# A change to a kernel

A Trainium2 kernel in Tile. Each change is traced through the code before it is run; then its result is given, and at the end why.

## The inputs

From the reference program:

~~~python
D_MODEL = 1024
BATCH = 1
SEQ = 1024
DEPTH = 1
CHUNK = 64
N_META = 16
META_PAD = CHUNK - N_META
A_HEADS = 6
A_DK = 64
A_DV = 64
A_WIDTH = A_HEADS * A_DV
B_HEADS = 6
B_HEADDIM = 64
B_WIDTH = B_HEADS * B_HEADDIM
B_GROUPS = 2
B_DSTATE = 128
B_CONV = 4
B_CONV_DIM = B_WIDTH + 2 * B_GROUPS * B_DSTATE
C_GROUPS = 16
C_GROUP_CH = 16
C_WIDTH = C_GROUPS * C_GROUP_CH
C_STATE = 64
D_MIX = A_WIDTH + B_WIDTH + C_WIDTH
D_FF = 4 * D_MODEL
SPLITS = (A_WIDTH, A_WIDTH, A_WIDTH, A_WIDTH, B_WIDTH, B_CONV_DIM, B_HEADS, C_WIDTH)
D_IN = sum(SPLITS)
ALPHA = (2 * DEPTH) ** 0.25
BETA = (8 * DEPTH) ** -0.25
LN_EPS = 1e-5
RMS_EPS = 1e-6
S5_MAX_RE = -1e-4
kernel_name = 'hybrid_hgrn2_ssd_s5_deepnorm'
_first_inputs = setup_inputs
_narrow_inputs = setup_inputs
~~~

The reference program's inputs, by name, type and shape:

~~~text
x: float32 [1, 1024, 1024]
meta_tokens: float32 [16, 1024]
w_in: float32 [1, 1024, 3078]
hgrn_lb_logits: float32 [1, 384]
hgrn_norm_w: float32 [1, 64]
m2_conv_w: float32 [1, 4, 896]
m2_conv_b: float32 [1, 896]
m2_dt_bias: float32 [1, 6]
m2_a_log: float32 [1, 6]
m2_d: float32 [1, 6]
m2_norm_w: float32 [1, 384]
s5_a_re: float32 [1, 16, 64]
s5_a_im: float32 [1, 16, 64]
s5_log_dt: float32 [1, 16]
s5_b_re: float32 [1, 16, 64, 16]
s5_b_im: float32 [1, 16, 64, 16]
s5_c_re: float32 [1, 16, 16, 64]
s5_c_im: float32 [1, 16, 16, 64]
s5_d: float32 [1, 256]
s5_glu_w: float32 [1, 256, 256]
s5_glu_b: float32 [1, 256]
w_out: float32 [1, 1024, 1024]
ln1_g: float32 [1, 1024]
ln1_b: float32 [1, 1024]
w_mlp_in: float32 [1, 1024, 4096]
w_mlp_out: float32 [1, 4096, 1024]
ln2_g: float32 [1, 1024]
ln2_b: float32 [1, 1024]
~~~

## The kernel

This version passes the check below. Parts that the changes do not touch are left out, as marked.

~~~python
from contextlib import ExitStack
import concourse.bass as bass
import concourse.tile as tile
from concourse import mybir
from concourse._compat import with_exitstack
F32 = mybir.dt.float32
F32R = mybir.dt.float32r
I32 = mybir.dt.int32
AF = mybir.ActivationFunctionType
ALU = mybir.AluOpType
AX = mybir.AxisListType
PSUM = bass.MemoryType.PSUM
DRAM = bass.MemoryType.DRAM
D = 1024
SEQ = 1024
META = 16
T = SEQ + META
KD = D // 128
DFF = 4096
# ... lines 20 to 23 left out
NCH = SEQ // 128
SL = 8
SJ = T // SL
# ... lines 27 to 43 left out
    for _ in range(3):
# ... lines 45 to 52 left out
def tile_trunk(ctx, tc, xT, x_tok, w_vdt, w_ch, w_out, w_mi, w_mo, glu_w, pack, kconst,
               ln_gb, out, dbg=None):
    nc = tc.nc
    V, S, G, PE = nc.vector, nc.scalar, nc.gpsimd, nc.tensor
    dbg = dbg or {}
    def dump(name, ap):
        if name in dbg:
            nc.sync.dma_start(out=dbg[name], in_=ap)
    def tt(e, out, a, b, op):
        e.tensor_tensor(out=out, in0=a, in1=b, op=op)
    def mul(e, out, a, b):
        e.tensor_tensor(out=out, in0=a, in1=b, op=ALU.mult)
    def add(e, out, a, b):
        e.tensor_tensor(out=out, in0=a, in1=b, op=ALU.add)
# ... lines 67 to 69 left out
        V.scalar_tensor_tensor(out=out, in0=a, scalar=s, in1=b, op0=op0, op1=op1)
# ... lines 71 to 75 left out
    def split(hi, lo, src, ehi="act"):
        if ehi == "act":
            S.copy(hi, src)
        else:
            V.tensor_copy(hi, src)
        sub(V, lo, src, hi.bitcast(F32))
    def mm3(out, wh, wl, xh, xl, start, stop):
        PE.matmul(out, wh, xh, start=start, stop=False)
        PE.matmul(out, wh, xl, start=False, stop=False)
        PE.matmul(out, wl, xh, start=False, stop=stop)
    const = ctx.enter_context(tc.tile_pool(name="const", bufs=1))
    small = ctx.enter_context(tc.tile_pool(name="small", bufs=2))
    dram = ctx.enter_context(tc.tile_pool(name="dram", bufs=1, space=DRAM))
    pk = const.tile([128, NPACK], F32, name="pk")
    kc = const.tile([128, 834], F32, name="kc")
    def pc(name, *dims):
        o, w = POFF[name]
        a = pk[:, o:o + w]
        if dims:
            a = a.rearrange("p (a b) -> p a b", a=dims[0])
        return a
    ident = kc[:, 0:128]
    tri_le = kc[:, 128:256]
# ... lines 99 to 103 left out
    def rsqrt(out, x, n):
# ... lines 105 to 108 left out
        ts(V, i.bitcast(I32), x.bitcast(I32), 1, op0=ALU.logical_shift_right)
        ts(V, out.bitcast(I32), i.bitcast(I32), -1.0, float(0x5F3759DF), ALU.mult, ALU.add)
        ts(V, h, x, -0.5)
        for _ in range(3):
# ... lines 113 to 115 left out
    def load_h(src):
        raw = wpool.tile([128, 512], F32, tag="raw", name="raw", bufs=4)
        nc.sync.dma_start(out=raw, in_=src)
        hi = wpool.tile([128, 512], F32R, tag="hi", name="hi")
        lo = wpool.tile([128, 512], F32R, tag="lo", name="lo")
        split(hi, lo, raw)
        return hi, lo
    def load_w(src):
        return [load_h(src[:, 512 * j:512 * j + 512]) for j in range(2)]
    def kslices(w):
        return [[p.rearrange("p (k m) -> p k m", k=4)[:, k] for p in h] for h in w for k in range(4)]
    wctx = ExitStack()
    wpool = wctx.enter_context(tc.tile_pool(name="w", bufs=4))
    xs_ctx = ExitStack()
    xpool = xs_ctx.enter_context(tc.tile_pool(name="x", bufs=1))
    xh = xpool.tile([128, KD, T], F32R, name="xh")
    xl = xpool.tile([128, KD, T], F32R, name="xl")
    hg = ExitStack()
    hpool = hg.enter_context(tc.tile_pool(name="hg", bufs=1, side="right", reuse_waits="tile"))
    zf = hpool.tile([128, 3, T], F32, name="zf")
    qr = hpool.tile([128, 3, T], F32, name="qr")
    vt = [hpool.tile([128, 384], F32, name=f"v{t}") for t in range(NCH + 1)]
    mb_small = const.tile([128, 9, 6], F32, name="dtraw")
# ... lines 139 to 144 stand in the diff
    wv = st0.enter_context(tc.tile_pool(name="wv", bufs=1, side="right"))
    wvh = wv.tile([128, KD, 390], F32R, name="wvh")
    wvl = wv.tile([128, KD, 390], F32R, name="wvl")
    ps0 = st0.enter_context(tc.tile_pool(name="ps0", bufs=8, space=PSUM))
    pv = {t: ps0.tile([128, 512], F32, tag="pv", name="pv") for t in range(1, 9)}
    for k in range(KD):
        wr = wv.tile([128, 390], F32, tag="wvr", name="wvr", bufs=2)
        nc.sync.dma_start(out=wr, in_=w_vdt[:, k, :])
        xr = wv.tile([128, T], F32, tag="xr", name="xr", bufs=2)
# ... lines 154 to 157 left out
        split(wvh[:, k], wvl[:, k], wr)
        split(xh[:, k], xl[:, k], xr)
        for t in range(1, 9):
            c0, n = tok(t)
            mm3(pv[t][:, 0:390], xh[:, k, c0:c0 + n], xl[:, k, c0:c0 + n],
                wvh[:, k], wvl[:, k], k == 0, k == KD - 1)
    for t in range(1, 9):
        S.copy(vt[t], pv[t][:, 0:384])
        V.tensor_copy(mb_small[:, t, :], pv[t][:, 384:390])
    p0 = ps0.tile([128, 512], F32, tag="pv", name="pv")
    for k in range(KD):
        mm3(p0[0:META, 0:390], xh[:, k, 0:META], xl[:, k, 0:META], wvh[:, k], wvl[:, k],
            k == 0, k == KD - 1)
    S.copy(vt[0][0:META], p0[0:META, 0:384])
    V.tensor_copy(mb_small[0:META, 0, :], p0[0:META, 384:390])
    st0.close()
    psG = ctx.enter_context(tc.tile_pool(name="psG", bufs=3, space=PSUM, reuse_waits="tile"))
    psM = ctx.enter_context(tc.tile_pool(name="psM", bufs=1, space=PSUM, reuse_waits="tile"))
    def pg():
        return psG.tile([128, 512], F32, tag="g", name="pg")
    def pm(tag, bufs):
        return psM.tile([128, 512], F32, tag=tag, name="pm_" + tag, bufs=bufs)
# ... lines 180 to 185 left out
    def gemm_ch(j, blocks, evac):
        w = kslices(load_w(w_ch[j]))
        for c0, n in blocks:
            ps = pg()
            for k in range(KD):
                mm3(ps[:, :n], w[k][0], w[k][1], xh[:, k, c0:c0 + n], xl[:, k, c0:c0 + n],
                    k == 0, k == KD - 1)
            evac(ps[:, :n], c0, n)
    u_d = dram.tile([2, 128, SL, SJ], F32, name="u_d")
    y_d = dram.tile([2, 128, SL, SJ], F32, name="y_d")
    mixA_d = dram.tile([128, 3, SEQ], F32, name="mixA_d")
    mixC_d = dram.tile([128, 2, SEQ], F32, name="mixC_d")
    def exp_small(out, x):
        k = spool.tile([128, 8], F32, name="ex_k", tag="ex_k")
        r = spool.tile([128, 8], F32, name="ex_r", tag="ex_r")
# ... lines 201 to 208 left out
        ts(V, out, out, 1.0, op0=ALU.add)
# ... lines 210 to 212 left out
    def s5_params():
        n8 = lambda nm: spool.tile([128, 8], F32, name=nm)
        are, aim, ldt = pc("are"), pc("aim"), pc("ldt")
        lre, dt, xr, ang = n8("lre"), n8("s5dt"), n8("xr5"), n8("ang")
        mag, th, om, em1 = n8("mag"), n8("th5"), n8("om5"), n8("em1")
        kq, r, s2, sn, cm1, cs = n8("kq"), n8("r5"), n8("s2"), n8("sn"), n8("cm1"), n8("cs")
        lr, li, nr, den, sre, sim, t0 = n8("lr"), n8("li"), n8("nr"), n8("den"), n8("sre"), n8("sim"), n8("t05")
        ts(V, lre, are, S5_MAX_RE, op0=ALU.min)
# ... lines 221 to 224 left out
        S.activation(out=th, in_=xr, func=AF.Tanh, scale=0.5)
# ... lines 226 to 235 left out
        S.activation(out=s2, in_=r, func=AF.Sin, scale=0.5)
        S.activation(out=sn, in_=r, func=AF.Sin)
        stt(cm1, s2, -2.0, s2, ALU.mult, ALU.mult)
        ts(V, cs, cm1, 1.0, op0=ALU.add)
# ... lines 240 to 270 left out
    def bc(a, shape, axes):
        for ax in axes:
            a = a.unsqueeze(ax)
        return a.to_broadcast(shape)
    S5T = {}
    def s5_small():
        cs, sn, mag, lr, li, sre, sim = s5_params()
        tmp = [spool.tile([128, 128], F32, name=f"cts{i}") for i in range(2)]
        sh = [128, 8, 16]
# ... lines 280 to 306 left out
    def s5_tables(ct):
# ... lines 308 to 316 left out
        while m < SJ:
            n = min(m, SJ - m)
            shp = [128, 4, n]
            cmul(V, er[:, :, m + 1:m + n + 1], ei[:, :, m + 1:m + n + 1], er[:, :, 1:n + 1], ei[:, :, 1:n + 1],
                 er[:, :, m:m + 1].to_broadcast(shp), ei[:, :, m:m + 1].to_broadcast(shp), [4, n], tg)
# ... lines 322 to 324 left out
        wt = spool.tile([128, 2, 4, 8, 16], F32, tag="bufA", name="wt")
        cmul(V, wt[:, 0], wt[:, 1], bc(S5T["bbr"][:, i4], sh4, [2]), bc(S5T["bbi"][:, i4], sh4, [2]),
             bc(pwr[:, :, 0:8], sh4, [3]), bc(pwi[:, :, 0:8], sh4, [3]), [4, 8, 16], tg)
        sh5 = [128, 4, 9, 16]
        cpr = spool.tile(sh5, F32, tag="cpr", name="cpr")
        cpn = spool.tile(sh5, F32, tag="cpn", name="cpn")
        cre, cim, ncr = pc("cre", 8)[:, i4], pc("cim", 8)[:, i4], S5T["ncr"][:, i4]
        cmul(V, cpr, None, bc(cre, sh5, [2]), bc(cim, sh5, [2]), bc(pwr, sh5, [3]), bc(pwi, sh5, [3]), [4, 9, 16], tg)
        cmul(V, cpn, None, bc(ncr, sh5, [2]), bc(cim, sh5, [2]), bc(pwi, sh5, [3]), bc(pwr, sh5, [3]), [4, 9, 16], tg)
        return dict(er=er, ei=ei, cpr=cpr, cpn=cpn, wt=wt)
    def s5_weights(ct, K):
        wt, cpr, cpn = K["wt"], K["cpr"], K["cpn"]
        W = spool.tile([128, 4, 2, 128], F32, tag="W5", name="W5")
        for i2 in range(2):
            ps = p_tr()
            for a in range(2):
                for ri in range(2):
                    o = (a * 2 + ri) * 128
                    PE.transpose(ps[:, o:o + 128], wt[:, ri, 2 * i2 + a].rearrange("p s c -> p (s c)"), ident)
            S.copy(W[:, 2 * i2:2 * i2 + 2].rearrange("p a r n -> p (a r n)"), ps)
        Tz = spool.tile([128, 8, 128], F32, tag="Tz", name="Tz")
        for g2 in range(2):
            KS = spool.tile([16, 4, 240], F32, tag="bufC", name="KS")
            V.memset(KS[:, :, 0:112], 0.0)
            ps = p_o()
            q0 = 64 * g2
            for i in range(4):
                for n, (l, r) in enumerate(((S5T["bbr"], cpr), (S5T["bbi"], cpn))):
                    PE.matmul(ps[0:16, i * 128:(i + 1) * 128], l[q0:q0 + 64, 4 * ct + i, :],
                              r[q0:q0 + 64, i, 0:8, :].rearrange("p s c -> p (s c)"),
# ... lines 355 to 369 stand in the diff
        ta = spool.tile([128, 2, 4, SJ], F32, tag="bufA", name="ta5")
        tb = spool.tile([128, 2, 4, SJ], F32, tag="bufC", name="tb5")
        for i in range(4):
            ps = p_sc()
            for ri in range(2):
                for g2 in range(2):
                    PE.matmul(ps[64 * g2:64 * g2 + 64, ri * SJ:(ri + 1) * SJ],
                              W[:, i, ri, 64 * g2:64 * g2 + 64], U[:, 2 * i + g2, :],
                              start=True, stop=True, skip_group_check=True)
            v = ps[:, 0:2 * SJ].rearrange("p (r j) -> p r j", r=2)
            sh = [128, 2, SJ]
            mul(V, ta[:, :, i], v, bc(er[:, i, 1:SJ + 1], sh, [1]))
            mul(V, tb[:, :, i], v, bc(ei[:, i, 1:SJ + 1], sh, [1]))
# ... lines 383 to 385 left out
        for ri in range(2):
            for i in range(4):
                V.tensor_tensor_scan(out=z[:, ri, i], data0=S5T["rho"][:, 4 * ct + i:4 * ct + i + 1].to_broadcast([128, SJ]),
# ... lines 389 to 392 left out
        tg = [spool.tile([128, 576], F32, tag=f"ctg{i}", name=f"ctg{i}") for i in range(2)]
        cmul(V, X[:, 0, :, 1:SJ], X[:, 1, :, 1:SJ], z[:, 0, :, 0:n], z[:, 1, :, 0:n],
             er[:, :, 1:SJ], ei[:, :, 1:SJ], [4, n], tg)
        Y = spool.tile([128, 8, SJ], F32, tag="bufC", name="Y5")
        for gs in ((0, 2, 4), (1, 3, 5), (6,), (7,)):
            ps = p_o()
            for a, g in enumerate(gs):
                i, q0 = g // 2, 64 * (g % 2)
                o = ps[:, a * SJ:(a + 1) * SJ]
                PE.matmul(o, K["Tz"][:, g, :], U[:, g, :], start=True, stop=False, skip_group_check=True)
                for ri, nm in enumerate(("cpr", "cpn")):
                    PE.matmul(o, K[nm][q0:q0 + 64, i, 1:9, :].rearrange("p s c -> p (s c)"),
                              X[q0:q0 + 64, ri, i, :], start=False, stop=(ri == 1), skip_group_check=True)
# ... lines 406 to 416 stand in the diff
        ts(V, p, p, 0.044715, 1.0, ALU.mult, ALU.add)
        mul(V, p, p, y)
        S.activation(out=p, in_=p, func=AF.Tanh, scale=GELU_C)
        stt(y, p, 1.0, y, ALU.add, ALU.mult)
# ... lines 421 to 427 stand in the diff
                ps = p_o()
                js = slice(2 + 64 * tb, 2 + 64 * tb + 64)
                pv_ = ps.rearrange("p (t j) -> p t j", t=SL)
                for ci in range(2):
                    PE.matmul(pv_, gw[:, ci, 128 * co:128 * co + 128], g2[ci][:, :, js],
                              start=(ci == 0), stop=(ci == 1))
                sg = sp2.tile([128, 512], F32, tag="glus", name="glus")
# ... lines 435 to 441 stand in the diff
            S.copy(dst[:, c0:c0 + n], ps)
        return f
    def ev_u(uch):
        def f(ps, c0, n):
            j0, nj = c0 // SL, n // SL
            S.copy(uch[:, :, j0:j0 + nj], ps.rearrange("p (j s) -> p s j", s=SL))
        return f
    sp2 = s5.enter_context(tc.tile_pool(name="s5b", bufs=1, side="right", reuse_waits="tile"))
    s5_small()
    K5 = s5_tables(0)
    Us = []
    for ct in range(2):
        uch = sp2.tile([128, SL, SJ], F32, tag="uch", name="uch")
        gemm_ch(ct, TB3, ev_u(uch))
        if ct == 0:
            s5_weights(0, K5)
            U = s5_in(0, uch)
            y0 = lambda: s5_half(0, K5, U)
    gemm_ch(2, TB3, ev_to(zf[:, 0]))
    g2 = [y0()]
    gemm_ch(3, TB3, ev_to(zf[:, 1]))
    K5 = s5_tables(1)
    s5_weights(1, K5)
    U = s5_in(1, uch)
    gemm_ch(4, TB3, ev_to(zf[:, 2]))
    g2.append(s5_half(1, K5, U))
    for ct in range(3):
        gemm_ch(5 + ct, TB2, ev_to(qr[:, ct]))
    s5_glu(g2)
# ... lines 471 to 477 stand in the diff
        lbl = pc("lbl")
        mx = const.tile([128, 3], F32, name="lbmx")
        ex = const.tile([128, 3], F32, name="lbex")
# ... lines 481 to 483 left out
        S.activation(out=ex, in_=ex, func=AF.Exp)
# ... lines 485 to 489 left out
    St = hw.tile([128, 3, 64], F32, name="St")
    HB = []
    for i in range(2):
        hb = dict(A=hw.tile([128, 3, 2, 128], F32, name=f"A{i}"), B=hw.tile([128, 3, 128], F32, name=f"B{i}"),
                  QK=hw.tile([128, 3, 128], F32, name=f"QK{i}"), P=hw.tile([128, 6, 128], F32, name=f"P{i}"),
                  F={h: hw.tile([128, 3, 128 // h], F32, name=f"F{h}_{i}") for h in (1, 2, 4, 8, 16, 32, 64, 128)})
        G.memset(hb["A"][0:64, :, 1, :], 0.0)
        G.memset(hb["A"][64:128, :, 0, :], 0.0)
        G.memset(hb["P"], 0.0)
        HB.append(hb)
    hms = slice(0, 64), slice(64, 128)
    def hg_gates(hb, c0, n):
        z = zf[:, :, c0:c0 + n]
        s1 = hw.tile([128, 3, 128], F32, tag="sg1", name="sg1", bufs=2)
        s2 = hw.tile([128, 3, 128], F32, tag="sg2", name="sg2", bufs=2)
        S.activation(out=s1[:, :, :n], in_=z, func=AF.Sigmoid)
        S.activation(out=s2[:, :, :n], in_=z, func=AF.Sigmoid, scale=-1.0)
        for ct in range(3):
            stt(hb["F"][1][:, ct, :n], s2[:, ct, :n], lb[:, ct:ct + 1], s1[:, ct, :n], ALU.mult, ALU.add)
            ts(G, hb["B"][:, ct, :n], s2[:, ct, :n], oml[:, ct:ct + 1], 0.0, ALU.mult, ALU.add)
    def hg_decay(hb, h, n, with_a):
# ... lines 511 to 513 left out
        if with_a:
            for hh, e in ((1, G), (0, V)):
                Av = hb["A"][hms[hh], :, hh, :n].rearrange("p c (b two l) -> p c b two l", two=2, l=h)[:, :, :, 1, :]
                mul(e, Av, Av, F[hms[hh], :, :, 0:1].to_broadcast([64, 3, nb, h]))
        mul(V, Bv[:, :, :, 0, :], Bv[:, :, :, 0, :], F[:, :, :, 1:2].to_broadcast([128, 3, nb, h]))
        mul(V, hb["F"][2 * h][:, :, :nb], F[:, :, :, 0], F[:, :, :, 1])
    def hg_keys(hb, n):
        ps = p_tr()
        for ct in range(3):
# ... lines 523 to 527 left out
        ps = p_tr()
        for ct in range(3):
# ... lines 530 to 540 left out
        ps = hg_state_mm(kd, vt[0], META)
        V.tensor_copy(St, ps)
    def hg_prep(c):
# ... lines 544 to 548 left out
        S.activation(out=sq, in_=q, func=AF.Sigmoid)
# ... lines 550 to 552 left out
        mul(G, hb["QK"], sq, hb["B"])
    def hg_level(c, h):
        hb = HB[c % 2]
        nbc = 64 // h
        ps = p_sc()
        for ct in range(3):
            Av = hb["A"][:, ct].rearrange("p g (b two l) -> p g b two l", two=2, l=h)[:, :, :, 1, :]
            PE.matmul(ps[:, ct * 128:ct * 128 + 128].rearrange("p (g b l) -> p g b l", g=2, l=h),
# ... lines 561 to 563 left out
        if h >= 32:
            for b in range(nbc):
                rows = slice(2 * h * b, 2 * h * b + h)
                S.copy(dst[rows, :, b], src[rows, :, b])
        else:
            lv = h.bit_length() - 1
            m = km[:, lv * 64:lv * 64 + 64].unsqueeze(1).to_broadcast([128, 6, 64])
            V.copy_predicated(dst, m.rearrange("p h (b l) -> p h b l", l=h), src)
        hg_decay(hb, h, 128, True)
    def hg_out(c):
# ... lines 574 to 576 left out
        for ct in range(3):
            PE.matmul(po[:, 384 + 2 * ct:386 + 2 * ct], hb["QK"][:, ct], ind2, start=(ct == 0), stop=False,
                      skip_group_check=True)
        for h in range(6):
            o = po[:, h * 64:h * 64 + 64]
            PE.matmul(o, hb["P"][:, h, :], v[:, h * 64:h * 64 + 64], start=False, stop=False, skip_group_check=True)
            PE.matmul(o, hb["A"][:, h // 2, h % 2, :], St[:, h // 2, :], start=False, stop=(h == 5),
                      skip_group_check=True)
        kd = hg_keys(hb, 128)
        ps = hg_state_mm(kd, v, 128)
        for ct in range(3):
            stt(St[:, ct], St[:, ct], hb["F"][128][:, ct, 0:1], ps[:, ct], ALU.mult, ALU.add)
        dg = small.tile([128, 6], F32, tag="dg", name="dg")
        S.copy(dg, po[:, 384:390])
        o = hw.tile([128, 6, 64], F32, tag="o", name="o", bufs=2)
        mul(G, o, v.rearrange("p (h v) -> p h v", h=6), bc(dg, [128, 6, 64], [2]))
# ... lines 593 to 599 stand in the diff
        ms = small.tile([128, 6], F32, tag="ms", name="ms")
        rs = small.tile([128, 6], F32, tag="rs", name="rs")
        V.tensor_reduce(out=ms, in_=sq, axis=AX.X, op=ALU.add)
        ts(V, ms, ms, 1.0 / 64, RMS_EPS, ALU.mult, ALU.add)
        rsqrt(rs, ms, 6)
        mul(V, o, o, bc(rs, [128, 6, 64], [2]))
        pt = p_tr()
        of = o.rearrange("p h v -> p (h v)")
        for ct in range(3):
            PE.transpose(pt[:, ct * 128:ct * 128 + 128], of[:, ct * 128:ct * 128 + 128], ident)
        mul(V, sgc, pt[:, 0:384].rearrange("p (c t) -> p c t", c=3), sgc)
        nc.sync.dma_start(out=mixA_d[:, :, c * 128:c * 128 + 128], in_=sgc)
        dump(f"mixA{c}", sgc)
    sg_d = dram.tile([128, 3, SEQ], F32, name="sg_d")
    sz_d = dram.tile([128, 3, SEQ], F32, name="sz_d")
    xb_d = dram.tile([128, 7, T], F32, name="xb_d")
    hnw = pc("hnw")
    def ev_silu(dst, w):
        def f(ps, c0, n):
            sg = stg.tile([128, 512], F32, tag="sig", name="sig")
            S.activation(out=sg[:, :n], in_=ps, func=AF.Sigmoid)
            stt(sg[:, :n], sg[:, :n], w, ps, ALU.mult, ALU.mult)
            nc.sync.dma_start(out=dst[:, c0 - META:c0 - META + n], in_=sg[:, :n])
        return f
    convw, convb = pc("convw", 7), pc("convb")
    def proj_xbc(ct):
        raw = stg.tile([128, T + 3], F32, tag="craw", name="craw", bufs=1)
        V.memset(raw[:, 0:3], 0.0)
        gemm_ch(14 + ct, TB3, ev_to(raw[:, 3:T + 3]))
        cv = stg.tile([128, T], F32, tag="cv", name="cv", bufs=1)
        S.activation(out=cv, in_=raw[:, 0:T], func=AF.Identity, scale=convw[:, ct, 0:1], bias=convb[:, ct:ct + 1])
        for w in range(1, 4):
            stt(cv, raw[:, w:w + T], convw[:, ct, w:w + 1], cv, ALU.mult, ALU.add)
        sg = raw[:, 0:T]
        S.activation(out=sg, in_=cv, func=AF.Sigmoid)
        mul(G, cv, cv, sg)
# ... lines 636 to 639 left out
    def hg_unit(c, j):
# ... lines 641 to 646 left out
        else:
            hg_norm(c, outs.pop(c))
    for st in range(LAG * (NCH - 1) + 10):
        units.append([(lambda c=c, j=st - LAG * c: hg_unit(c, j)) for c in range(NCH) if 0 <= st - LAG * c < 10])
# ... lines 651 to 654 left out
    for j, tl in enumerate(tiles):
        tl()
        want = len(units) * (j + 1) // len(tiles)
        while done < want:
            for f in units[done]:
                f()
            done += 1
    wk.close()
    hg.close()
# ... lines 664 to 673 stand in the diff
        x, e, s, w, q, dA = f48("mx"), f48("me"), f48("msx"), f48("mw"), f48("mq"), f48("dA")
        sh = [128, 9, 6]
        add(V, x.rearrange("p (c h) -> p c h", c=9), mb_small, bc(pc("dtb"), sh, [1]))
        S.activation(out=e, in_=x, func=AF.Abs)
        S.activation(out=e, in_=e, func=AF.Exp, scale=-1.0)
        ts(V, q, e, 2.0, op0=ALU.add)
        V.reciprocal(q, q)
        mul(V, s, e, q)
        mul(V, w, s, s)
        ts(V, q, w, 1.0 / 15)
        for c in (13, 11, 9, 7, 5, 3):
            stt(q, q, 1.0 / c, w, ALU.add, ALU.mult)
        stt(q, q, 1.0, s, ALU.add, ALU.mult)
        ts(V, q, q, 2.0)
        stt(x, x, 0.0, q, ALU.max, ALU.add)
        ae = const.tile([128, 6], F32, name="ae")
        S.activation(out=ae, in_=pc("alog"), func=AF.Exp)
        ts(V, ae, ae, -1.0)
        mul(V, dA.rearrange("p (c h) -> p c h", c=9), x.rearrange("p (c h) -> p c h", c=9), bc(ae, sh, [1]))
        ps = p_o()
        ea, ds, el = f48("ea"), f48("ds"), f48("el")
        for j, (l, o) in enumerate(((tri_le, ea), (tri_gt, ds), (ones_m, el))):
            PE.matmul(ps[:, 64 * j:64 * j + 48], l, dA[:, 6:54], start=(j == 0), stop=False, skip_group_check=True)
        PE.matmul(ps[0:META, 256:262], tri_gt[0:META, 0:META], dA[0:META, 0:6], start=False, stop=True,
                  skip_group_check=True)
        for j, o in enumerate((ea, ds, el)):
            S.activation(out=o[:, 6:54], in_=ps[:, 64 * j:64 * j + 48], func=AF.Exp)
        S.activation(out=ds[0:META, 0:6], in_=ps[0:META, 256:262], func=AF.Exp)
        dh = const.tile([128, 54], F32R, name="dAh")
        dl = const.tile([128, 54], F32, name="dAl")
        V.tensor_copy(dh, dA)
        sub(V, dl, dA, dh.bitcast(F32))
        gth = const.tile([128, 128], F32R, name="gth")
        V.tensor_copy(gth, tri_gt)
        m54.update(dt=x, ea=ea, ds=ds, el=el, dh=dh, dl=dl, gth=gth)
# ... lines 709 to 715 stand in the diff
        for j in range(2):
            PE.transpose(p2[0:n, j * 128:j * 128 + 128], xb[:, 3 + j, 0:n], ident)
        xs = mb.tile([128, 6, 64], F32, tag="xs", name="xs", bufs=2)
        S.copy(xs[0:n].rearrange("p h v -> p (h v)"), p1[0:n, 0:384])
        bt = mb.tile([128, 256], F32, tag="bt", name="bt")
        S.copy(bt[0:n], p2[0:n, 0:256])
        sh = [n, 6, 64]
        xd = mb.tile([128, 6, 64], F32, tag="xd", name="xd", bufs=2)
        xe = mb.tile([128, 6, 64], F32, tag="xe", name="xe")
        mul(V, xd[0:n], xs[0:n], bc(col("dt", c)[0:n], sh, [2]))
        mul(G, xe[0:n], xd[0:n], bc(col("ds", c)[0:n], sh, [2]))
        return xs, xd, xe, bt
    def mb_state_mm(bt, xe, n):
        ps = p_sc()
        for g in range(2):
            PE.matmul(ps[:, g * 192:g * 192 + 192], bt[0:n, g * 128:g * 128 + 128],
                      xe[0:n, 3 * g:3 * g + 3].rearrange("p h v -> p (h v)"),
                      start=(g == 0), stop=(g == 1), skip_group_check=True)
        return ps[:, 0:384].rearrange("p (h v) -> p h v", h=6)
# ... lines 735 to 761 stand in the diff
                      skip_group_check=True)
        sc = mb.tile([128, 2, 128], F32, tag="scm", name="scm")
# ... lines 764 to 770 stand in the diff
                      skip_group_check=True)
        for g in range(2):
            PE.matmul(pf[:, g * 192:g * 192 + 192], xb[:, 5 + g, :],
                      S2[:, 3 * g:3 * g + 3].rearrange("p h v -> p (h v)"), start=(g == 0), stop=(g == 1),
# ... lines 775 to 791 stand in the diff
        rs = small.tile([128, 2], F32, tag="rsm", name="rsm")
        for g in range(2):
            S.activation(out=sq[:, g * 192:g * 192 + 192], in_=yf[:, g * 192:g * 192 + 192], func=AF.Square,
                         accum_out=ms[:, g:g + 1])
        ts(V, ms, ms, 1.0 / 192, RMS_EPS, ALU.mult, ALU.add)
        rsqrt(rs, ms, 2)
        mnw = pc("mnw")
# ... lines 799 to 827 stand in the diff
            ps = pg()
            for k in range(n):
                mm3(ps, h[:, k], l[:, k], w[k][half][0], w[k][half][1], k == 0, k == n - 1)
            if first:
# ... lines 832 to 853 stand in the diff
        mv = small.tile([128, 2], F32, tag="mv", name="mv")
        V.bn_aggr(out=mv, in_=st.rearrange("p a b -> p (a b)"))
        ve = small.tile([128, 1], F32, tag="lve", name="lve")
        rs = small.tile([128, 1], F32, tag="lrs", name="lrs")
        nm = small.tile([128, 1], F32, tag="lnm", name="lnm")
        ts(V, ve, mv[:, 1:2], LN_EPS, op0=ALU.add)
# ... lines 860 to 867 stand in the diff
            ps = p_sc()
            for j in range(4):
                k = 4 * q + j
                PE.transpose(ps[:, j * 128:j * 128 + 128], acc[t][:, k * 128:k * 128 + 128], ident)
# ... lines 872 to 938 stand in the diff
    c = np.ascontiguousarray
    x = f["x"][0]
# ... lines 941 to 943 left out
    xT = c(np.concatenate([f["meta_tokens"], x], axis=0).T)
    w_vdt = c(np.concatenate([i, dt], axis=1).reshape(KD, 128, 390).transpose(1, 0, 2))
    cols = np.concatenate([u, fr, q, g, z, xbc], axis=1)
    nt = cols.shape[1] // 128
    w_ch = c(cols.reshape(KD, 128, nt, 128).transpose(2, 1, 0, 3).reshape(nt, 128, 1024))
    w_out = c(f["w_out"][0].reshape(8, 128, D))
    w_mi = c(f["w_mlp_in"][0].reshape(KD, 128, 32, 128).transpose(2, 1, 0, 3).reshape(32, 128, 1024))
    w_mo = c(f["w_mlp_out"][0].reshape(32, 128, D))
    glu = c(f["s5_glu_w"][0].reshape(2, 128, 256).transpose(1, 0, 2))
    def rows(a):
# ... lines 954 to 956 left out
    p = {
        "convw": f["m2_conv_w"][0].reshape(4, 7, 128).transpose(2, 1, 0).reshape(128, 28),
        "convb": f["m2_conv_b"][0].reshape(7, 128).T,
        "lbl": f["hgrn_lb_logits"][0].reshape(3, 128).T,
        "hnw": np.concatenate([f["hgrn_norm_w"][0]] * 2).reshape(128, 1),
        "s5d": f["s5_d"][0].reshape(2, 128).T,
        "glub": f["s5_glu_b"][0].reshape(2, 128).T,
# ... lines 964 to 967 left out
        "dtb": rows(f["m2_dt_bias"][0]), "alog": rows(f["m2_a_log"][0]), "md": rows(f["m2_d"][0]),
        "mnw": rows(f["m2_norm_w"][0]),
    }
    pack = c(np.concatenate([p[n].reshape(128, wd) for n, wd in _PACK], axis=1))
# ... lines 972 to 984 left out
    ln_gb = c(np.stack([f["ln1_g"][0], f["ln1_b"][0], f["ln2_g"][0], f["ln2_b"][0]]))
    return dict(xT=xT, x_tok=c(x), w_vdt=w_vdt, w_ch=w_ch, w_out=w_out, w_mi=w_mi, w_mo=w_mo, glu_w=glu,
                pack=pack, kconst=kconst, ln_gb=ln_gb)
# ... lines 988 to 999 left out
~~~

## The check

Each version is built for the chip and then run in the instruction-level simulator with its race detector on. The run must end, and the outputs must be finite and agree with the reference within bounds. A version can fail by a data race, a semaphore race, a deadlock, NaN or inf, wrong values, a read of memory that it has not written, or a refusal by the build. The simulator fills memory that was never written with NaN and refuses most reads of bytes that still belong to an earlier tile. Tile gives a tile its slot at its first write; tiles of one tag take their slots in the order in which the code first writes them, while other ready work may be reordered; a deadlock over slots is found when the kernel is built. The race detector takes semaphore waits and drains, with what follows from them, as order. Queue order serves between TensorE's matmuls and transposes, except in the row-tile case below; on another engine it does not order a compute instruction's write after an earlier compute instruction's read, whatever the distance. It also counts as data races, when nothing orders them, two engines on one PSUM bank and 32-partition quadrant, reads included; two matmuls from different row tiles of one tiling mode into one bank and quadrant; and two Pool instructions in which different Q7 cores both read or both write the same 16 partitions, the cores being counted from each operand's start partition. A wait on an engine's compute instruction covers its earlier compute instructions. Most reads of SBUF or PSUM bytes last written under another tensor's name are refused, padding included.

## Change 1, to the kernel above

~~~diff
--- before.py
+++ after.py
@@ -139,6 +139,7 @@
     G.memset(mb_small, 0.0)
     def tok(t):
         return (0, META) if t == 0 else (META + 128 * (t - 1), 128)
+    stg = hg.enter_context(tc.tile_pool(name="stg", bufs=2, side="right", reuse_waits="tile"))
     s5 = ExitStack()
     spool = s5.enter_context(tc.tile_pool(name="s5", bufs=1, side="right"))
     st0 = ExitStack()
@@ -355,15 +356,15 @@
                               start=(n == 0), stop=(n == 1), skip_group_check=True)
             S.copy(KS[:, :, 112:240], ps[0:16, :].rearrange("p (a n) -> p a n", a=4))
             for s in range(8):
-                nc.gpsimd.dma_start(out=Tz.rearrange("p (i g) n -> p i g n", g=2)[16 * s:16 * s + 16, :, g2],
+                nc.sync.dma_start(out=Tz.rearrange("p (i g) n -> p i g n", g=2)[16 * s:16 * s + 16, :, g2],
                                     in_=KS[:, :, 16 * s:16 * s + 128])
         K.update(W=W, Tz=Tz)
     def s5_in(ct, uch):
         U = sp2.tile([128, 8, SJ], F32, tag="U5", name="U5")
-        nc.gpsimd.dma_start(out=u_d[ct], in_=uch)
+        nc.sync.dma_start(out=u_d[ct], in_=uch)
         uv = u_d[ct].rearrange("(g c) s j -> s c g j", c=16)
         for s in range(8):
-            nc.gpsimd.dma_start(out=U[16 * s:16 * s + 16], in_=uv[7 - s])
+            nc.sync.dma_start(out=U[16 * s:16 * s + 16], in_=uv[7 - s])
         return U
     def s5_half(ct, K, U):
         W, er, ei = K["W"], K["er"], K["ei"]
@@ -406,11 +407,11 @@
             S.copy(Y[:, gs[0]:gs[-1] + 1:2], ps[:, 0:len(gs) * SJ].rearrange("p (g j) -> p g j", j=SJ))
         yv = y_d[ct].rearrange("(g c) t j -> t c g j", c=16)
         for t in range(8):
-            nc.gpsimd.dma_start(out=yv[t], in_=Y[16 * t:16 * t + 16])
+            nc.sync.dma_start(out=yv[t], in_=Y[16 * t:16 * t + 16])
         y = sp2.tile([128, T], F32, name=f"g2{ct}")
-        p = spool.tile([128, T], F32, tag="bufA", name="gp")
-        nc.gpsimd.dma_start(out=y, in_=y_d[ct].rearrange("p t j -> p (t j)"))
-        nc.gpsimd.dma_start(out=p, in_=u_d[ct].rearrange("p t j -> p (t j)"))
+        p = sp2.tile([128, T], F32, tag="uch", name="gp")
+        nc.sync.dma_start(out=y, in_=y_d[ct].rearrange("p t j -> p (t j)"))
+        nc.sync.dma_start(out=p, in_=u_d[ct].rearrange("p t j -> p (t j)"))
         dump(f"s5y{ct}", y)
         stt(y, p, pc("s5d")[:, ct:ct + 1], y, ALU.mult, ALU.add)
         mul(V, p, y, y)
@@ -421,7 +422,7 @@
         return y.rearrange("p (t j) -> p t j", t=SL)
     def s5_glu(g2):
         gw = sp2.tile([128, 2, 256], F32, name="gw")
-        nc.gpsimd.dma_start(out=gw, in_=glu_w)
+        nc.sync.dma_start(out=gw, in_=glu_w)
         for co in range(2):
             mc = spool.tile([128, SEQ], F32, tag="bufC", name="mc")
             for tb in range(2):
@@ -435,7 +436,7 @@
                 S.activation(out=sg, in_=ps, func=AF.Sigmoid, bias=pc("glub")[:, co:co + 1], scale=0.5)
                 dst = mc[:, 512 * tb:512 * tb + 512].rearrange("p (j t) -> p t j", t=SL)
                 stt(dst, g2[co][:, :, js], 0.5, sg.rearrange("p (t j) -> p t j", t=SL), ALU.mult, ALU.mult)
-            nc.gpsimd.dma_start(out=mixC_d[:, co], in_=mc)
+            nc.sync.dma_start(out=mixC_d[:, co], in_=mc)
             dump(f"mixC{co}", mc)
     def ev_to(dst):
         def f(ps, c0, n):
@@ -471,7 +472,6 @@
     s5.close()
     wk = ExitStack()
     hw = wk.enter_context(tc.tile_pool(name="hw", bufs=1, side="right", reuse_waits="tile"))
-    stg = wk.enter_context(tc.tile_pool(name="stg", bufs=2, side="right", reuse_waits="tile"))
     lb = const.tile([128, 3], F32, name="lb")
     oml = const.tile([128, 3], F32, name="oml")
     def hg_bounds():
@@ -593,7 +593,7 @@
         add(V, o, o, po[:, 0:384].rearrange("p (h v) -> p h v", h=6))
         return o
     def hg_norm(c, o):
-        sgc = stg.tile([128, 3, 128], F32, tag="sgc", name="sgc")
+        sgc = hw.tile([128, 3, 128], F32, tag="sgc", name="sgc", bufs=2)
         nc.sync.dma_start(out=sgc, in_=sg_d[:, :, c * 128:c * 128 + 128])
         sq = hw.tile([128, 6, 64], F32, tag="sq", name="sq")
         S.activation(out=sq, in_=o, func=AF.Square)
@@ -664,10 +664,16 @@
     xs_ctx.close()
     wctx.close()
     wpool = ctx.enter_context(tc.tile_pool(name="w2", bufs=8, reuse_waits="tile"))
-    mbx = ExitStack()
     accp = ctx.enter_context(tc.tile_pool(name="acc", bufs=1, reuse_waits="tile"))
     acc = [accp.tile([128, D], F32, name=f"acc{t}") for t in range(NCH)]
+    gb = accp.tile([128, 2, D], F32, name="gb")
+    rp = ctx.enter_context(tc.tile_pool(name="rp", bufs=2, reuse_waits="tile"))
+    ffp = ctx.enter_context(tc.tile_pool(name="ff", bufs=8, reuse_waits="tile"))
+    mbx = ExitStack()
     mb = mbx.enter_context(tc.tile_pool(name="mb", bufs=1, reuse_waits="tile"))
+    h1p = ctx.enter_context(tc.tile_pool(name="h1a", bufs=1, side="right", reuse_waits="tile"))
+    h1 = [[h1p.tile([128, KD, 512], F32R, name=f"h1_0_{j}") for j in range(2)], None]
+    mixB_d = dram.tile([128, 3, SEQ], F32, name="mixB_d")
     f48 = lambda nm: const.tile([128, 54], F32, name=nm)
     m54 = {}
     def mb_dt():
@@ -709,7 +715,7 @@
     S2 = mb.tile([128, 6, 64], F32, name="S2")
     def col(nm, c):
         return m54[nm][:, 6 * c:6 * c + 6]
-    def mb_keys(xb, c, n, keep):
+    def mb_keys(xb, c, n):
         p1, p2 = p_tr(), p_o()
         for j in range(3):
             PE.transpose(p1[0:n, j * 128:j * 128 + 128], xb[:, j, 0:n], ident)
@@ -735,27 +741,31 @@
     def mb_meta():
         xb = mb.tile([128, 7, 128], F32, tag="xb", name="xb", bufs=2)
         nc.sync.dma_start(out=xb[:, 0:5, 0:META], in_=xb_d[:, 0:5, 0:META])
-        _, _, xe, bt = mb_keys(xb, 0, META, False)
+        _, _, xe, bt = mb_keys(xb, 0, META)
         V.tensor_copy(S2, mb_state_mm(bt, xe, META))
-    mp = ExitStack()
-    def mb_chunk(c):
+    MS = {}
+    def mb_load(c):
         c0 = META + 128 * c
         xb = mb.tile([128, 7, 128], F32, tag="xb", name="xb", bufs=2)
         nc.sync.dma_start(out=xb, in_=xb_d[:, :, c0:c0 + 128])
         sz = mb.tile([128, 3, 128], F32, tag="sz", name="sz", bufs=2)
         nc.sync.dma_start(out=sz, in_=sz_d[:, :, 128 * c:128 * c + 128])
+        MS[c] = dict(xb=xb, sz=sz)
+    def mb_scores(c):
+        m = MS[c]
+        xb = m["xb"]
         L = mb.tile([128, 6, 128], F32, tag="L", name="L")
-        rh = mb.tile([128, 6, 128], F32R, tag="rh", name="rh")
-        rl = mb.tile([128, 6, 128], F32R, tag="rl", name="rl")
-        sh = [128, 6, 128]
-        mul(G, rh, bc(tri_le, sh, [1]), bc(col("dh", c + 1).bitcast(F32), sh, [2]))
-        mul(G, rl, bc(tri_le, sh, [1]), bc(col("dl", c + 1), sh, [2]))
         for g in range(2):
+            rh = mb.tile([128, 3, 128], F32R, tag="rh", name="rh")
+            rl = mb.tile([128, 3, 128], F32R, tag="rl", name="rl")
+            sh, hs = [128, 3, 128], slice(3 * g, 3 * g + 3)
+            mul(G, rh, bc(tri_le, sh, [1]), bc(col("dh", c + 1).bitcast(F32)[:, hs], sh, [2]))
+            mul(G, rl, bc(tri_le, sh, [1]), bc(col("dl", c + 1)[:, hs], sh, [2]))
             ps = p_sc()
             o = ps[:, 0:384].rearrange("p (h t) -> p h t", h=3)
-            PE.matmul(o, m54["gth"], rh[:, 3 * g:3 * g + 3], start=True, stop=False)
-            PE.matmul(o, m54["gth"], rl[:, 3 * g:3 * g + 3], start=False, stop=True)
-            S.activation(out=L[:, 3 * g:3 * g + 3], in_=o, func=AF.Exp)
+            PE.matmul(o, m54["gth"], rh, start=True, stop=False)
+            PE.matmul(o, m54["gth"], rl, start=False, stop=True)
+            S.activation(out=L[:, hs], in_=o, func=AF.Exp)
         ps = p_sc()
         for g in range(2):
             PE.matmul(ps[:, g * 128:g * 128 + 128], xb[:, 3 + g, :], xb[:, 5 + g, :], start=(g == 0), stop=(g == 1),
@@ -764,7 +774,12 @@
         mul(V, sc, ps[:, 0:256].rearrange("p (g t) -> p g t", g=2), bc(tri_le, [128, 2, 128], [1]))
         L4 = L.rearrange("p (g h) t -> p g h t", g=2)
         mul(V, L4, L4, bc(sc, [128, 2, 3, 128], [2]))
-        xs, xd, xe, bt = mb_keys(xb, c + 1, 128, True)
+        m["L"] = L
+        m["keys"] = mb_keys(xb, c + 1, 128)
+    def mb_out(c):
+        m = MS[c]
+        xb, L = m["xb"], m["L"]
+        xs, xd, xe, bt = m["keys"]
         py, pf = p_o(), p_tr()
         for h in range(6):
             PE.matmul(py[:, h * 64:h * 64 + 64], L[:, h, :], xd[:, h, :], start=(h == 0), stop=(h == 5),
@@ -775,17 +790,20 @@
                       skip_group_check=True)
         sh6 = [128, 6, 64]
         y = mb.tile(sh6, F32, tag="y", name="y", bufs=2)
+        mul(G, xs, xs, bc(pc("md"), sh6, [2]))
         mul(V, y, pf[:, 0:384].rearrange("p (h v) -> p h v", h=6), bc(col("ea", c + 1), sh6, [2]))
-        mul(G, xs, xs, bc(pc("md"), sh6, [2]))
         add(V, y, y, py[:, 0:384].rearrange("p (h v) -> p h v", h=6))
         add(G, y, y, xs)
         ps = mb_state_mm(bt, xe, 128)
         mul(V, S2, S2, bc(col("el", c + 1), sh6, [2]))
         add(V, S2, S2, ps)
+        m["y"] = y
+    def mb_norm(c):
+        m = MS[c]
+        sz, yf = m["sz"], m["y"].rearrange("p h v -> p (h v)")
         pz = p_tr()
         for j in range(3):
             PE.transpose(pz[:, j * 128:j * 128 + 128], sz[:, j], ident)
-        yf = y.rearrange("p h v -> p (h v)")
         mul(V, yf, yf, pz[:, 0:384])
         sq = mb.tile([128, 384], F32, tag="sqm", name="sqm")
         ms = small.tile([128, 2], F32, tag="msm", name="msm")
@@ -799,29 +817,27 @@
         for g in range(2):
             gs = slice(g * 192, g * 192 + 192)
             stt(yf[:, gs], yf[:, gs], rs[:, g:g + 1], mnw[:, gs], ALU.mult, ALU.mult)
+    def mb_final(c, keep):
+        yf = MS.pop(c)["y"].rearrange("p h v -> p (h v)")
         pt = p_tr()
         for j in range(3):
             PE.transpose(pt[:, j * 128:j * 128 + 128], yf[:, j * 128:j * 128 + 128], ident)
-        mh = mb.tile([128, 3, 128], F32R, tag="mh", name="mh", bufs=2)
-        ml = mb.tile([128, 3, 128], F32R, tag="ml", name="ml", bufs=2)
-        split(mh.rearrange("p c t -> p (c t)"), ml.rearrange("p c t -> p (c t)"), pt[:, 0:384])
-        if f"mixB{c}" in dbg:
-            tmpd = mb.tile([128, 384], F32, tag="dbgm", name="dbgm")
-            V.tensor_copy(tmpd, pt[:, 0:384])
-            dump(f"mixB{c}", tmpd)
-        return mh, ml
-    mb_dt()
-    for n_ in ("dt", "ea", "ds", "el"):
-        dump("m_" + n_, m54[n_])
-    mb_meta()
+        if keep:
+            mh = mb.tile([128, 3, 128], F32R, tag="mh", name="mh", bufs=2)
+            ml = mb.tile([128, 3, 128], F32R, tag="ml", name="ml", bufs=2)
+            split(mh.rearrange("p c t -> p (c t)"), ml.rearrange("p c t -> p (c t)"), pt[:, 0:384])
+            return mh, ml
+        S.copy(yf, pt[:, 0:384])
+        nc.sync.dma_start(out=mixB_d[:, :, 128 * c:128 * c + 128], in_=yf.rearrange("p (c t) -> p c t", c=3))
     def part_split(src_d, n, t):
         src = mb.tile([128, 3, 128], F32, tag="pf", name="pf", bufs=2)
         nc.sync.dma_start(out=src[:, 0:n], in_=src_d[:, :, t * 128:t * 128 + 128])
-        h = mb.tile([128, 3, 128], F32R, tag="ph", name="ph", bufs=2)
-        l = mb.tile([128, 3, 128], F32R, tag="pl", name="pl", bufs=2)
+        h = mb.tile([128, 3, 128], F32R, tag="mh", name="ph", bufs=2)
+        l = mb.tile([128, 3, 128], F32R, tag="ml", name="pl", bufs=2)
         split(h[:, 0:n], l[:, 0:n], src[:, 0:n])
         return h, l
-    def part_mm(w, h, l, t, first):
+    def part_mm(w, hl, t, first):
+        h, l = hl
         n = len(w)
         for half in range(2):
             cs = slice(512 * half, 512 * half + 512)
@@ -832,22 +848,7 @@
                 stt(acc[t][:, cs], acc[t][:, cs], ALPHA, ps, ALU.mult, ALU.add)
             else:
                 add(V, acc[t][:, cs], acc[t][:, cs], ps)
-    for t in range(NCH):
-        nc.sync.dma_start(out=acc[t], in_=x_tok[t * 128:(t + 1) * 128, :])
-    wc = [load_w(w_out[6 + k]) for k in range(2)]
-    for t in range(NCH):
-        h, l = part_split(mixC_d, 2, t)
-        part_mm(wc, h, l, t, True)
-    wa = [load_w(w_out[k]) for k in range(3)]
-    for t in range(NCH):
-        h, l = part_split(mixA_d, 3, t)
-        part_mm(wa, h, l, t, False)
-    h1p = ctx.enter_context(tc.tile_pool(name="h1", bufs=1, side="right", reuse_waits="tile"))
-    h1 = [[h1p.tile([128, KD, 512], F32R, name=f"h1_{half}_{j}") for j in range(2)] for half in range(2)]
-    gb = mb.tile([128, 2, D], F32, name="gb1")
-    for j in range(2):
-        nc.sync.dma_start(out=gb[:, j], in_=ln_gb[j:j + 1, :].to_broadcast([128, D]))
-    def layer_norm(x, gbt, tmp_pool):
+    def layer_norm(x, e):
         st = small.tile([128, 2, 6], F32, tag="bst", name="bst")
         for j in range(2):
             V.bn_stats(out=st[:, j], in_=x[:, 512 * j:512 * j + 512])
@@ -860,8 +861,11 @@
         rsqrt(rs, ve, 1)
         stt(nm, mv[:, 0:1], -1.0, rs, ALU.mult, ALU.mult)
         S.activation(out=x, in_=x, func=AF.Identity, scale=rs, bias=nm)
-        mul(V, x, x, gbt[:, 0])
-        add(V, x, x, gbt[:, 1])
+        mul(e, x, x, gb[:, 0])
+        add(e, x, x, gb[:, 1])
+    def load_gb(j0):
+        for j in range(2):
+            nc.sync.dma_start(out=gb[:, j], in_=ln_gb[j0 + j:j0 + j + 1, :].to_broadcast([128, D]))
     def h1_transpose(t):
         half, tt_ = t // 4, t % 4
         for q in range(2):
@@ -872,67 +876,130 @@
             pv4 = ps.rearrange("p (k t) -> p k t", k=4)
             cs = slice(tt_ * 128, tt_ * 128 + 128)
             split(h1[half][0][:, 4 * q:4 * q + 4, cs], h1[half][1][:, 4 * q:4 * q + 4, cs], pv4)
-    wb = [load_w(w_out[3 + k]) for k in range(3)]
-    for t in range(NCH):
-        h, l = mb_chunk(t)
-        part_mm(wb, h, l, t, False)
-        layer_norm(acc[t], gb, mb)
-        dump(f"h1_{t}", acc[t])
-        h1_transpose(t)
-    mbx.close()
     NF = 4
-    ffp = ctx.enter_context(tc.tile_pool(name="ff", bufs=6, reuse_waits="tile"))
-    rp = ctx.enter_context(tc.tile_pool(name="rp", bufs=2, reuse_waits="tile"))
-    def mlp_up(f):
-        w = kslices(load_w(w_mi[f]))
-        fh = ffp.tile([128, SEQ], F32R, tag="fh", name="fh")
-        fl = ffp.tile([128, SEQ], F32R, tag="fl", name="fl")
-        return w, fh, fl
-    def mlp_up_half(u, half):
-        w, fh, fl = u
+    NP = DFF // 128 // NF
+    seen = set()
+    def ff_tiles():
+        return (ffp.tile([128, 512], F32R, tag="fh", name="fh"), ffp.tile([128, 512], F32R, tag="fl", name="fl"))
+    def up(w, fhl, half):
         ps = pg()
         for k in range(KD):
             mm3(ps, w[k][0], w[k][1], h1[half][0][:, k], h1[half][1][:, k], k == 0, k == KD - 1)
         r = rp.tile([128, 512], F32, tag="r", name="r")
         S.activation(out=r, in_=ps, func=AF.Relu)
         mul(V, r, r, r)
-        cs = slice(512 * half, 512 * half + 512)
-        split(fh[:, cs], fl[:, cs], r)
-    gb2 = rp.tile([128, 2, D], F32, name="gb2", bufs=1)
-    for j in range(2):
-        nc.sync.dma_start(out=gb2[:, j], in_=ln_gb[2 + j:3 + j, :].to_broadcast([128, D]))
-    def down(p, ups, t, half, wd):
-        cs = slice(512 * half, 512 * half + 512)
-        tk = slice(t * 128, t * 128 + 128)
+        split(fhl[0], fhl[1], r)
+    def down(fs, wd, t, dh):
+        cs = slice(512 * dh, 512 * dh + 512)
+        tk = slice((t % 4) * 128, (t % 4) * 128 + 128)
         ps = pg()
         for j in range(NF):
-            _, fh, fl = ups[j]
-            mm3(ps, fh[:, tk], fl[:, tk], wd[j][0], wd[j][1], j == 0, j == NF - 1)
-        if p == 0:
+            mm3(ps, fs[j][0][:, tk], fs[j][1][:, tk], wd[j][0], wd[j][1], j == 0, j == NF - 1)
+        if (t, dh) in seen:
+            add(V, acc[t][:, cs], acc[t][:, cs], ps)
+        else:
+            seen.add((t, dh))
             stt(acc[t][:, cs], acc[t][:, cs], ALPHA, ps, ALU.mult, ALU.add)
+    def up_units(p, halves, fs):
+        us = []
+        ws = {}
+        def one(j, half):
+            if j not in ws:
+                ws[j] = kslices(load_w(w_mi[p * NF + j]))
+            fs[half][j] = ff_tiles()
+            up(ws[j], fs[half][j], half)
+        for j0 in range(0, NF, 2):
+            for half in halves:
+                for j in (j0, j0 + 1):
+                    us.append(lambda j=j, half=half: one(j, half))
+        return us
+    def down_units(p, halves, fs, last=()):
+        us = []
+        wd = {}
+        def one(t, dh):
+            if dh not in wd:
+                wd[dh] = [load_h(w_mo[p * NF + j][:, 512 * dh:512 * dh + 512]) for j in range(NF)]
+            down([fs[t // 4][j] for j in range(NF)], wd[dh], t, dh)
+        def end(t):
+            layer_norm(acc[t], V if t % 2 else G)
+            nc.sync.dma_start(out=out[t * 128:(t + 1) * 128, :], in_=acc[t])
+        ts_ = [t for h in halves for t in range(4 * h, 4 * h + 4)]
+        if last and len(halves) == 1:
+            for t in ts_:
+                us += [lambda t=t: one(t, 0), lambda t=t: one(t, 1), lambda t=t: end(t)]
         else:
-            add(V, acc[t][:, cs], acc[t][:, cs], ps)
-    npc = DFF // 128 // NF
-    for p in range(npc):
-        ups = []
-        if p == 0:
-            for j in range(2):
-                ups.append(mlp_up(j))
-            for half in range(2):
-                for u in ups:
-                    mlp_up_half(u, half)
-        for j in range(len(ups), NF):
-            u = mlp_up(p * NF + j)
-            ups.append(u)
-            for half in range(2):
-                mlp_up_half(u, half)
-        for half in range(2):
-            wd = [load_h(w_mo[p * NF + j][:, 512 * half:512 * half + 512]) for j in range(NF)]
-            for t in range(NCH):
-                down(p, ups, t, half, wd)
-                if p == npc - 1 and half == 1:
-                    layer_norm(acc[t], gb2, rp)
-                    nc.sync.dma_start(out=out[t * 128:(t + 1) * 128, :], in_=acc[t])
+            for dh in range(2):
+                for t in ts_:
+                    us.append(lambda t=t, dh=dh: one(t, dh))
+                    if dh == 1 and t // 4 in last:
+                        us.append(lambda t=t: end(t))
+        return us
+    def piece(p, halves, last=()):
+        fs = {h: [None] * NF for h in halves}
+        return up_units(p, halves, fs) + down_units(p, halves, fs, last)
+    def run(*streams):
+        n = max(len(x) for x in streams)
+        pos = [0] * len(streams)
+        for i in range(1, n + 1):
+            for j, x in enumerate(streams):
+                while pos[j] < len(x) * i // n:
+                    x[pos[j]]()
+                    pos[j] += 1
+    for t in range(NCH):
+        nc.sync.dma_start(out=acc[t], in_=x_tok[t * 128:(t + 1) * 128, :])
+    load_gb(0)
+    mb_dt()
+    for n_ in ("dt", "ea", "ds", "el"):
+        dump("m_" + n_, m54[n_])
+    def part_units(src_d, rows, ts_, first):
+        us = []
+        w = []
+        def one(t):
+            if not w:
+                w.extend(load_w(w_out[r]) for r in rows)
+            part_mm(w, part_split(src_d, len(rows), t), t, first)
+        return [lambda t=t: one(t) for t in ts_]
+    def mamba(c):
+        return [lambda: mb_load(c), lambda: mb_scores(c), lambda: mb_out(c), lambda: mb_norm(c)]
+    h0, h1_ = range(0, 4), range(4, 8)
+    pend = {}
+    mba = [mb_meta] + sum([mamba(c) for c in h0], [])
+    run(part_units(mixC_d, (6, 7), range(NCH), True) + part_units(mixA_d, (0, 1, 2), range(NCH), False), mba)
+    wb = []
+    def partB(t):
+        if not wb:
+            wb.extend(load_w(w_out[3 + k]) for k in range(3))
+        part_mm(wb, mb_final(t, True), t, False)
+    for t in h0:
+        partB(t)
+        layer_norm(acc[t], G)
+        dump(f"h1_{t}", acc[t])
+    for t in h0:
+        h1_transpose(t)
+    mbb = sum([mamba(c) + [lambda c=c: mb_final(c, False)] for c in h1_], [])
+    run(piece(0, [0]) + piece(1, [0]), mbb)
+    for f in part_units(mixB_d, (3, 4, 5), h1_, False):
+        f()
+    for t in h1_:
+        layer_norm(acc[t], G)
+        dump(f"h1_{t}", acc[t])
+    mbx.close()
+    h1q = ctx.enter_context(tc.tile_pool(name="h1b", bufs=1, reuse_waits="tile"))
+    h1[1] = [h1q.tile([128, KD, 512], F32R, name=f"h1_1_{j}") for j in range(2)]
+    fs2 = {h: [None] * NF for h in range(2)}
+    u2 = up_units(2, [0, 1], fs2)
+    u2[0]()
+    u2[1]()
+    for t in h1_:
+        h1_transpose(t)
+    load_gb(2)
+    for f in u2[2:] + down_units(2, [0, 1], fs2):
+        f()
+    for p in range(3, NP):
+        for f in piece(p, [0, 1], last=(0,) if p == NP - 1 else ()):
+            f()
+    for f in piece(0, [1]) + piece(1, [1], last=(1,)):
+        f()
 def _layout(inputs):
     import numpy as np
     f = {k: np.asarray(v) for k, v in inputs.items()}
~~~

### Trace

1. Hunks in diff order.
 - `stg` moves to the `hg` stack, opened before `s5` and `st0`.
 - S5 DMAs move from `nc.gpsimd` to `nc.sync` (`Tz`, `u_d`, `U`, `y_d`, `gw`, `mixC_d`).
 - `gp` moves from `spool` tag "bufA" to `sp2` tag "uch".
 - `sgc` moves to `hw`, bufs=2.
 - `gb`, `rp`, `ffp`, `h1a` are opened before the Mamba part; `mixB_d` is new.
 - `mb_chunk` becomes `mb_load`, `mb_scores`, `mb_out`, `mb_norm`, `mb_final`; `rh`/`rl` shrink to 3 heads.
 - `part_split` shares tags "mh"/"ml"; `layer_norm` takes an engine.
 - The MLP is split into half-sequence units, interleaved by `run`.

2. `stg` lifetime. The right side is stacked hg, stg, s5, wv; closing is `st0.close()`, `s5.close()`, `wk.close()`, `hg.close()`. The order is last in, first out, and `stg` outlives `proj_xbc`. Its printed tiles are sig 2 x 2048, craw 4172, cv 4160, about 12.5 KB now also present in the S5 phase. The S5 total cannot be formed because `spool` lines are left out.

3. DMA engine change. Does any moved DMA need the software path? `Tz`, `KS`, `U`, `uch`, `Y`, `gw` are all F32, with no cast or accumulate. The Trainium skill's DMA page restricts casts and accumulation to GpSimd and allows plain copies on SP. These qualify. A `U` load has 16 x 8 runs of 130 floats, far below the descriptor limit.

4. `gp` in tag "uch", one slot. The order of tiles is uch(0), uch(1), gp(0), gp(1). When `y0()` is traced, uch(1) still has a later reader, `out=u_d[ct], in_=uch` in `s5_in(1, uch)`. Does gp(0) wait for something behind it? That store needs only the evacuations of `gemm_ch(1)`. It writes `u_d[1]`, while gp(0) reads `u_d[0]`, bytes that do not overlap. Nothing gp(0) produces feeds the store. The store can be scheduled first and free the slot, so no cycle is shown here.

5. Space in the Mamba phase, bytes per partition. w2 holds 4 x 2048 + 16 x 2048 = 40960. acc is 32768, gb 8192, r 4096, ff 32768, h1a 32768. mb: xb 7168, sz 3072, L 3072, rh+rl 3072, scm 1024, xs 3072, bt 1024, xd 3072, xe 1536, y 3072, sqm 1536, mh+ml 6144, pf 3072, S2 1536, in all 41472. The sum is 193024, plus const (kc 3336, pk near 4 KB, the small tables) of about 11 KB and small of about 1 KB. That is near 205000 against about 208 KiB. It fits on this count, with part of `pk` unseen. After `mbx.close()`, `h1b` takes 32768 of the freed 41472.

6. `rh`/`rl` halves. Each g multiplies `tri_le` by `col(...)[:, hs]`, shape [128, 3, 128], and the matmul takes the whole tile into 384 columns. The single slot is reused for g=1 after the g=0 matmuls, which come earlier. Writers precede readers, and shapes agree.

7. First `run`: streams `part_units(...)` (16 units) and `mba` = `mb_meta` plus 4 x 4 = 17 units. `mamba(c)` is load, scores, out, norm only; `mb_final` is not in it for c = 0..3. It is called later by `partB(t)`, traced after the whole run. Which tiles must live that long? `m["y"]` does, as `MS.pop(c)["y"]` is read in `mb_final`.

8. Slots of "y": `y = mb.tile(sh6, F32, tag="y", name="y", bufs=2)`. y(0) takes slot 0, y(1) slot 1. In `mb_out(2)`, y(2) is first written by `mul(V, y, pf[:, 0:384]...)`. It needs y(0) released. The last readers of y(0) are the transposes `PE.transpose(pt[...], yf[...], ident)` in `mb_final(0, True)`. Could the scheduler bring those forward, as in step 4? Unlike the store there, they write a `pt = p_tr()` tile, so the order of that tag decides.

9. `p_tr` order after `mb_norm(1)`:
 - `mb_keys` for c=2: p1
 - `mb_out(2)`: pf(2)
 - `mb_norm(2)`: pz(2)
 - `mb_keys` for c=3: p1
 - `mb_out(3)`: pf(3)
 - `mb_norm(3)`: pz(3)
 - `mb_final(0)`: pt(0)

 pf(2) is written by PE and is released only after the multiply that writes y(2). pz(2) can be written from `sz`, but its reader `mul(V, yf, yf, pz[:, 0:384])` updates y(2), so it is held too. pf(3) and pz(3) are held likewise by y(3), which needs y(1), freed only in `mb_final(1)`.

10. How many `p_tr` slots would let pt(0) through? Four tiles are held (pf(2), pz(2), pf(3), pz(3)), so pt(0) needs a fifth. The definition of `p_tr` is in left-out lines, but the bound is printed. By the skill's PSUM page there are 8 banks; `psG` has bufs=3, and each `psM` tile `[128, 512]` F32 fills a bank. Five remain, shared with `p_o` and `p_sc`. If those have tags of their own, `p_tr` has at most 3. If they shared its tag, the held `py` tiles would also count against the five.

11. The cycle: y(2) waits for the release of y(0); y(0) waits for the transposes into pt(0); pt(0) waits its turn and a slot behind pf(2) and pz(2); these wait for y(2). With 2 slots it closes at p1 of chunk 3, with 3 slots at pz(3). PE reordering cannot help, since tiles of one tag are first written in code order.

12. Contrast with the second half: `mbb` uses `mamba(c) + [lambda c=c: mb_final(c, False)]`, so each y is finished within its chunk and two slots suffice. Only the first half holds four.

13. Remaining places. `mh`/`ml`: part tiles are consumed by `part_mm` in the same unit. `ff`: `piece(0, [0])` holds 4 of 8, and the 8 for p=2 fit exactly. h1[1] is assigned before `h1_transpose(4)`. `layer_norm` on G touches only `acc` and `gb`, both SBUF, legal for Pool.

14. Forecast: the build finds a slot deadlock in the first interleaved run, at chunk 2's `y`, whose slot is held by chunk 0 until `mb_final(0)`. It does not depend on schedule timing and precedes any simulation.

Verdict before the run: it deadlocks (chance of passing: 4 in 100).

### Result

The version was refused by the build.

~~~text
ValueError: Not enough space for pool "wv" with 35.5625 kb per partition, max_allocated=0 in MemoryType.SB. There was 24.25 kb per partition left
  Pool allocated at kernel.py:146
  line 1064, in kernel: tile_trunk(tc, out=out, **aps)
~~~

## Trying a fix

The message says that `wv` asks for 35.5625 kb where 24.25 kb is left. `wvh` and `wvl` take 24960 bytes, two `wvr` 3120, two `xr` 8320; padded, that is the 35.5625. The moved `stg` stands under `s5` and `wv`: two `sig`, `craw` and `cv` pad to 12448 bytes, 12.15625 kb. The shortfall is 11.3125 kb, so without `stg` `wv` fits. No `stg` tile is written before `st0.close()`. The repair tried here opens `stg` after `wv` closes, while `s5` is still open, and lets it outlive `s5`. The right stack forbids opening `stg` above an open `s5` and closing it after `s5`; the left side, above `x`, allows it, and `hg.close()` still precedes `xs_ctx.close()`. Step 11's cycle is a second fault behind this one: four `y` tiles live in two slots. It gets four slots.

~~~diff
--- before.py
+++ after.py
@@ -140,5 +140,4 @@
     def tok(t):
         return (0, META) if t == 0 else (META + 128 * (t - 1), 128)
-    stg = hg.enter_context(tc.tile_pool(name="stg", bufs=2, side="right", reuse_waits="tile"))
     s5 = ExitStack()
     spool = s5.enter_context(tc.tile_pool(name="s5", bufs=1, side="right"))
@@ -173,4 +172,5 @@
     V.tensor_copy(mb_small[0:META, 0, :], p0[0:META, 384:390])
     st0.close()
+    stg = hg.enter_context(tc.tile_pool(name="stg", bufs=2, reuse_waits="tile"))
     psG = ctx.enter_context(tc.tile_pool(name="psG", bufs=3, space=PSUM, reuse_waits="tile"))
     psM = ctx.enter_context(tc.tile_pool(name="psM", bufs=1, space=PSUM, reuse_waits="tile"))
@@ -790,5 +790,5 @@
                       skip_group_check=True)
         sh6 = [128, 6, 64]
-        y = mb.tile(sh6, F32, tag="y", name="y", bufs=2)
+        y = mb.tile(sh6, F32, tag="y", name="y", bufs=4)
         mul(G, xs, xs, bc(pc("md"), sh6, [2]))
         mul(V, y, pf[:, 0:384].rearrange("p (h v) -> p h v", h=6), bc(col("ea", c + 1), sh6, [2]))
~~~

Without `stg`, about 36.4 kb is free for `wv`. Afterwards `stg` leaves 24.25 kb, and the printed `sp2` tiles need 20.25. Four `y` slots hold chunks 0 to 3 until `mb_final`, which breaks the cycle. They add 3072 bytes to the Mamba phase, near 208000 of about 212,800 with `pk` only estimated. The risks are that total, a left-out tile in `sp2`, and the late store that frees `uch` for `gp`. A pass is somewhat more likely than not. Chance of passing: 62 in 100.

The patched version passed the check.

The run confirms that `wv` fits and that the left-side `stg` and four `y` slots pass the check; it was not run on a chip. The patch cures the fault for the check. It gives up `stg` being open during the first projection, where no printed line uses it, and 3072 bytes for `y`. Neither hunk was tested alone, so the run does not prove the `y` cycle or that its hunk was needed.

## Why change 1 failed

The deciding rule is capacity: all pools open together must fit in one partition, about 208 KiB usable by the Trainium skill's SBUF page. Before the change, `stg` was opened on `wk` after `s5.close()`, and that later opening protected `wv`, with only about 0.84 KiB to spare.

On a chip. The build refuses this version, so no program exists and nothing reaches a chip.

The trace in hindsight. Step 2 went wrong. It saw "about 12.5 KB now also present in the S5 phase" and closed because "The S5 total cannot be formed". A lower bound was enough. With 32-byte padding the printed tiles give `wpool` 24576, `xpool` 66560, `hpool` 38784, `stg` 12448, `wv` 36416, `kc` 3360, the printed `spool` tiles 27488 and other printed `const` tiles 3360. That sum is 212992 bytes, exactly 208 KiB, before `pk`, `er`, `ei` and the `small` tiles are added. Step 5 added up only the later Mamba phase.

Steps 8 to 11 describe a separate slot cycle on "y", likely but shown by no run, since the space refusal came first. The patched version does not have it: `bufs=4` gives each of the four held chunks a slot. Step 14 was wrong to rank that cycle first.

To carry over. When a change opens a pool earlier, add up every pool live at the tightest moment it now spans, and if some tiles are not printed, test whether the printed ones alone already reach the limit.
